# A change to a kernel

A Trainium2 kernel in raw Bass. Each change is traced through the code before it is run; then its result is given, and at the end why.

## The inputs

From the reference program:

~~~python
D_MODEL = 1024
BATCH = 1
SEQ = 256
DEPTH = 2
HEAD_DIM = 64
GROUP_W = D_MODEL // 4
MIX_W = 4 * GROUP_W
DIFF_HEADS = GROUP_W // HEAD_DIM
DIFF_QK_DIM = HEAD_DIM // 2
CONV_W = GROUP_W
CONV_KERNEL = 31
GMLP_HEADS = GROUP_W // HEAD_DIM
GMLP_W = GROUP_W
CHUNK = 128
FOX_HEADS = GROUP_W // HEAD_DIM
FOX_W = GROUP_W
D_FF = ((8 * D_MODEL // 3 + 127) // 128) * 128
Q_BLOCK = 128
N_MOD = 9
EPS = 1e-6
NEG_INF = -1e30
DIFF_Q0 = 0
DIFF_K0 = DIFF_Q0 + DIFF_HEADS * 2 * DIFF_QK_DIM
DIFF_V0 = DIFF_K0 + DIFF_HEADS * 2 * DIFF_QK_DIM
CONV0 = DIFF_V0 + DIFF_HEADS * HEAD_DIM
GMLP0 = CONV0 + 2 * CONV_W
FOX_Q0 = GMLP0 + 2 * GMLP_W
FOX_K0 = FOX_Q0 + FOX_W
FOX_V0 = FOX_K0 + FOX_W
FOX_F0 = FOX_V0 + FOX_W
IN_COLS = FOX_F0 + FOX_HEADS
HG_HEADS = 4
HG_DK = 128
HG_DV = 128
HG_WIDTH = HG_HEADS * HG_DK
HG_CHUNK = 64
AT_HEADS = 8
AT_KV_HEADS = 2
AT_HEAD_DIM = 64
AT_WIDTH = AT_HEADS * AT_HEAD_DIM
AT_KV_WIDTH = AT_KV_HEADS * AT_HEAD_DIM
WINDOW = 128
ATT_BLOCK = 128
def setup_inputs(seed=0):
    out = dict(first_inputs(seed))
    for name, value in second_inputs(seed + 1).items():
        if name != "x":
            out[name + "_2"] = value
    return out
def setup_inputs(seed=0):
    import zlib
    import numpy as np
    out = dict(_drawn_inputs(seed))
    spreads = {}
    factors = {'diff_qk_g': 5.321,
     'diff_out_g': 3.071,
     'conv_b': 4.621,
     'conv_norm_g': 3.65,
     'conv_norm_b': 8.0,
     'gmlp_norm_g': 7.01,
     'gmlp_norm_b': 8.0,
     'fox_qk_g': 8.0}
    for name, (base, spread) in spreads.items():
        noise = np.random.default_rng([zlib.crc32(name.encode()), seed]).standard_normal(out[name].shape)
        drawn = base * np.exp(spread * noise) if base else spread * noise
        out[name] = __import__('jax').numpy.asarray(drawn.astype(out[name].dtype))
    for name, factor in factors.items():
        out[name] = (out[name] * factor).astype(out[name].dtype)
    return out
~~~

## The kernel

This version passes the check below. Parts that the changes do not touch are left out, as marked.

~~~python
import math
from contextlib import ExitStack
import concourse.bass as bass
from concourse import mybir
ALU = mybir.AluOpType
ACT = mybir.ActivationFunctionType
AX = mybir.AxisListType
F32 = mybir.dt.float32
F32R = mybir.dt.float32r
BF16 = mybir.dt.bfloat16
I32 = mybir.dt.int32
U8 = mybir.dt.uint8
# ... lines 13 to 33 left out
def program(nc, x, c, ada_w, ada_b, norm_g, ffn1_w_in, ffn1_w_out, ffn2_w_in, ffn2_w_out, w_in, w_out,
# ... lines 35 to 39 left out
    S = x.shape[1]
# ... lines 41 to 45 left out
    CONVK = conv_w.shape[1]
# ... lines 47 to 50 left out
    with ExitStack() as ctx:
# ... lines 52 to 62 left out
        u8 = sb("u8", [P, 2048])
# ... lines 64 to 74 left out
        blk64 = sb("blk64", [P, P])
# ... lines 76 to 79 left out
        amask = sb("amask", [P, 384])
# ... lines 81 to 107 left out
        xs = u8[:, :].rearrange("p (a d) -> p a d", a=2)
        hid32 = u8[:, 0:512].rearrange("p (a f) -> p a f", a=2)
# ... lines 110 to 161 left out
        S1 = u8[:, 0:1536].rearrange("p (h k) -> p h k", h=4)
# ... lines 163 to 166 left out
        ps = ctx.enter_context(nc.psum_tensor("ps", [P, 8, 512], F32))
# ... lines 168 to 171 left out
        hi_done, lo_done, unit_used = sem("hi_done"), sem("lo_done"), sem("unit_used")
# ... lines 173 to 186 left out
        dve_step, pe_step, act_step, pool_step = sem("dve_step"), sem("pe_step"), sem("act_step"), sem("pool_step")
# ... lines 188 to 197 left out
        ms_ready, y_ready = sem("ms_ready"), sem("y_ready")
# ... lines 199 to 250 left out
        TAPS = 2 * CONVK
# ... lines 252 to 295 left out
        def _(sp):
# ... lines 297 to 317 left out
            for L in layers():
                for kind, j, k0 in parts(L.b):
                    n, l = L.sub(j), L.l
                    m = n + 1 if n < 5 else 0
                    if kind == "ffn":
# ... lines 323 to 341 left out
                        def group(i, two=None, odd=0):
                            tiles = m and two is not None
# ... lines 344 to 346 left out
                            if tiles:
                                tile_of(two, odd, 0)
                            gu(k0 + 3, 1, i * 256 + 256, i)
                            if tiles:
                                tile_of(two, odd, 1)
                            load(L, k0 + 4, whole(as2, k0 + 4, rows2(wd, l, i, GROUPS)), i)
                            if tiles:
# ... lines 354 to 372 left out
                    def tiles(i):
                        for q in (2 * i - 6, 2 * i - 5):
                            if 0 <= q < 24:
                                sp.wait_ge(adam_used, 24 * (m - 1) + q + 1)
                                sp.sem_inc(sp_waited, 1)
                                at = 3072 * (m % 3) + 1024 * (q % 3)
                                sp.dma_start(adam[:, q % 2, :], ada_chunks[(m // 3) * KC + q // 3, :, at:at + 1024]
                                             ).then_inc(adam_loaded[q % 2], 16)
                    if L.b == 0:
                        for i, (name, col, form) in enumerate(ZU1):
                            k = k0 + i
                            if form == "F":
                                with nc.allow_non_contiguous_dma(reason="four columns of forget logits"):
# ... lines 386 to 388 left out
                            tiles(i)
                        for g in range(4):
                            load(L, k0 + 11 + g, whole(as2, k0 + 11 + g, rows2(w_out, l, ORDER[g], 4)))
                            tiles(11 + g)
# ... lines 393 to 416 left out
        def seq(L, per, k):
            before = LAYERS * per[0] if L.b else 0
            return before + L.l * per[L.b] + k
        NZ = (len(ZU1), len(ZU2))
        ROUNDS, TURNS, OUTS, SQS = (3, 2), (2, 2), (4, 3), (4, 1)
# ... lines 422 to 427 left out
        u8h = [u8[:, 0:1024], u8[:, 1024:2048]]
        sq8h = [sq8[:, 0:1024], sq8[:, 1024:2048]]
        s0f = S0[:, :, :].rearrange("p h k -> p (h k)")
        s1f = u8[:, 0:1536]
# ... lines 432 to 450 left out
        def _(pe):
# ... lines 452 to 668 left out
            def turn(L, t, probs):
                pe.wait_ge(s["pnorm"], seq(L, TURNS, t + 1))
# ... lines 671 to 675 left out
            def values(L, t, v, pt, place):
                pe.wait_ge(s["pt"], seq(L, TURNS, t + 1))
# ... lines 678 to 682 left out
            def head_stat(L, e, q, m, src, dst):
                pe.wait_ge(s["sq"], seq(L, SQS, q + 1))
                for b in range(len(dst)):
                    ins = pe.matmul(dst[b], m[:, :], src[:, b * 512:b * 512 + 512], start=True, stop=True)
                ins.then_inc(ms_ready, 1)
# ... lines 688 to 731 left out
            def mix1(L, n, j, k0):
# ... lines 733 to 754 left out
                def att_scores(g):
                    if g:
                        pe.wait_ge(s["pt"], seq(L, TURNS, 1))
# ... lines 758 to 772 left out
                def branch(q, order):
                    wh, wl = as4(whi, (at + q) % 3), as4(wlo, (at + q) % 3)
                    split_ready(L, at + q)
                    for r, kcs in order:
                        for kc in kcs:
# ... lines 778 to 783 left out
                            if q == 0 and (r, kc) == (0, 2):
                                pe.wait_ge(s["o"], seq(L, OUTS, 2))
# ... lines 786 to 826 left out
                level(8)
                z(16)
                hgrn_values()
                turn(L, 1, SA)
                z(17)
                att_values(1)
                head_stat(L, 0, 0, ones_128, sq8, [ps[:, 2, :], ps[:, 3, :]])
                z(18)
                whole = [(r, range(4)) for r in range(4)]
                pe.wait_ge(s["o"], seq(L, OUTS, 1))
                branch(0, [(0, (0, 1)), (2, (0, 1)), (0, (2, 3)), (2, (2, 3)), (1, range(4)), (3, range(4))])
                pe.wait_ge(z_copied[1], l * NZ[1] + 19)
                branch(1, whole)
                pe.wait_ge(s["o"], seq(L, OUTS, 3))
                branch(2, whole)
                pe.wait_ge(s["att_read"], l + 1)
                branch(3, whole)
                project(0, 0)
                project(0, 1).then_inc(unit_used, 1)
                project(1, 0)
                project(1, 1).then_inc(unit_used, 1)
                project(2, 0)
                project(3, 0)
                project(2, 1).then_inc(unit_used, 1)
                project(3, 1).then_inc(unit_used, 1)
            def mix0(L, n, j, k0):
                l, m, at = L.l, n + 1, k0 + len(ZU1)
                def z(i):
                    unit_z(L, n, k0, i, ZU1[i][2])
                def halves(name):
                    return zt[name].rearrange("p (c t) -> p c t", c=2)
                def diff_scores(c):
                    dq, dk = halves("dq"), halves("dk")
                    if c == 0:
                        pe.wait_ge(s["diffqk"], l + 1)
                    else:
                        pe.wait_ge(s["scores_read"], seq(L, ROUNDS, 1))
                    scores(L, st, dq, lambda r, w, ch: dk[r:r + w, ch, :],
                           lambda h: (64 * (h % 2) + 32 * c, h // 2), 32)
                def taps(first, last):
                    for d in range(first, last):
                        ch, tap = divmod(d, CONVK)
                        if d == 0:
                            pe.wait_ge(s["conv_in"], l + 1)
                        pe.wait_ge(diag_ready, TAPS * l + d + 1)
                        pe.matmul(ps[:, PVB, ch * S:ch * S + S], diag[d % RING], ypad[:, ch, tap:tap + S],
                                  start=(tap == 0), stop=(tap == CONVK - 1)).then_inc(diag_used, 1)
                def attend(t, name, bank):
                    v = zt[name].rearrange("p (b e) -> p b e", b=2)
                    values(L, t, lambda h, b: v[:, b, 64 * h:64 * h + 64], PT1,
                           lambda h: ps[64 * (h % 2):64 * (h % 2) + 64, bank, (h // 2) * S:(h // 2) * S + S])
                def project(e, a):
                    k, u = at + e, ORDER[e]
                    split_ready(L, k)
                    wh, wl = as2(whi, k % 3), as2(wlo, k % 3)
                    t = slice(a * P, a * P + P)
                    for b in range(2):
                        for f in range(2):
                            ins = tok3(ps[:, accb(n, a) + b, :], xh[:, 2 * u + f, t], xl[:, 2 * u + f, t],
                                       wh[:, f, 512 * b:512 * b + 512], wl[:, f, 512 * b:512 * b + 512],
                                       start=(e == 0 and f == 0), stop=(e == 3 and f == 1), skip_group_check=True)
                        if e == 3 and not (a and b):
                            ins.then_inc(acc_done, 1)
                    return ins
                first_units(L, n, k0)
                z(2)
                z(3)
                z(4)
                z(5)
                pe.wait_ge(s["gv"], l + 1)
                v = zt["gv"].rearrange("p (b e) -> p b e", b=2)
                for h_ in range(4):
                    for b in range(2):
                        col = (h_ // 2) * S + b * P
                        ins = pe.matmul(ps[64 * (h_ % 2):64 * (h_ % 2) + 64, PVB, col:col + P],
                                        v[:, b, 64 * h_:64 * h_ + 64], wsT[:, 4 * l + h_, :], start=True, stop=True)
                ins.then_inc(s["gmix"], 1)
                head_stat(L, 0, 0, blk32, sq8, [ps[:, 6, :], ps[:, 7, :]])
                z(6)
                z(7)
# ... lines 907 to 929 stand in the diff
                cx, csq = halves("ca"), halves("cg")
                pe.wait_ge(s["conv_done"], 2 * l + 2)
                for ch in range(2):
                    ins = pe.matmul(ps[:, 0, 0:S], ones_d[:, :], cx[:, ch, :], start=(ch == 0), stop=(ch == 1))
                ins.then_inc(s["cmean"], 1)
                attend(1, "fv", PVB)
                pe.wait_ge(s["sq"], seq(L, SQS, 4))
                for ch in range(2):
                    ins = pe.matmul(ps[:, 0, S:2 * S], ones_d[:, :], csq[:, ch, :], start=(ch == 0), stop=(ch == 1))
                ins.then_inc(ms_ready, 1)
                project(0, 1).then_inc(unit_used, 1)
                modulation(m, 1)
                project(1, 1).then_inc(unit_used, 1)
                modulation(m, 2)
                pe.wait_ge(s["o"], seq(L, OUTS, 3))
                project(2, 0)
                modulation(m, 3)
                project(2, 1).then_inc(unit_used, 1)
                modulation(m, 4)
                pe.wait_ge(s["o"], seq(L, OUTS, 4))
                project(3, 0)
                modulation(m, 5)
                project(3, 1).then_inc(unit_used, 1)
            for L in layers():
                for kind, j, k0 in parts(L.b):
                    (ffn if kind == "ffn" else mix1 if L.b else mix0)(L, L.sub(j), j, k0)
        @block.scalar
        def _(act):
            act.dma_start(h[:, :, :], x.rearrange("b (a p) d -> p (b a) d", p=P)).then_inc(x_loaded, 16)
            act.dma_start(bias0[0:1, :], ada_b[0:1, 0:2048]).then_inc(bias_loaded, 16)
            st = Steps(act, act_step)
            act.wait_ge(c_loaded, 16)
            act.activation(condT[:, 1, :], condT[:, 0, :], ACT.Sigmoid).then_inc(act_setup, 1)
            def setup_kept_out():
                act.wait_ge(setup_turned, 1)
                for t, n in enumerate(STAGE_ROWS):
                    act.activation(prm[:, t * P:t * P + n], ps[:, 3, t * P:t * P + n], ACT.Copy)
                act.activation(wsT[:, :, :].rearrange("p h t -> p (h t)"),
                               ps[:, 4:6, :].rearrange("p b n -> p (b n)"), ACT.Copy).then_inc(setup_kept, 1)
            def setup_exps():
                act.wait_ge(s["lam"], 1)
                act.activation(lamb[:, 4:8], lamb[:, 0:4], ACT.Exp)
                act.activation(lbt[:, 2:4, :], lbt[:, 0:2, :], ACT.Exp).then_inc(act_setup, 1)
            def setup_log():
                act.wait_ge(s["lam"], 2)
                act.activation(lbt[:, 5, :], lbt[:, 4, :], ACT.Ln).then_inc(act_setup, 1)
            def hi(L, k, i=0):
                act.wait_ge(raw_loaded[k % 3], LOADED * L.turn(k, i) + LOADED)
                act.wait_ge(unit_used, L.unit(k, i) + 1)
                if L.b == 0 and unit_form(L, k) == "F":
                    act.activation(as8(whi, k % 3)[:, :, 0:4], as8(raw, k % 3)[:, :, 0:4],
                                   ACT.Copy).then_inc(hi_done, 1)
                else:
                    act.activation(whi[:, k % 3, :], raw[:, k % 3, :], ACT.Copy).then_inc(hi_done, 1)
            def used(L, k, i=0):
                act.wait_ge(unit_used, L.unit(k, i) + 4)
            def square(n, a, f):
                act.wait_ge(h_ready, 4 * (n - 1) + 2 * a + f + 1)
                if a and n in LAZY:
                    act.wait_ge(sq_ready, 4 * n + f + 1)
                act.activation(junk[:, f, :], h[:, a, 512 * f:512 * f + 512], ACT.Square, scale=ROOT_W ** 0.5 / 32,
                               accum_out=ssq[:, 2 * a + f:2 * a + f + 1]).then_inc(sq_ready, 1)
            def post_square(n, a, f, scale):
                acc_ready(act, n, a, f)
                if a:
                    act.wait_ge(ysq_ready, 4 * (n - 6) + f + 1)
                    if n < SUBS - 1:
                        act.wait_ge(sq_ready, 4 * (n + 1) + f + 1)
                act.activation(junk[:, f, :], ps[:, ACC + 2 * a + f, :], ACT.Square, scale=scale,
                               accum_out=psq[:, 2 * a + f:2 * a + f + 1]).then_inc(ysq_ready, 1)
            def upper_x(n, a, f):
                act.wait_ge(xt_done, 4 * n + 2 * a + f + 1)
                act.activation(xh[:, 4 * f:4 * f + 4, a * P:a * P + P],
                               ps[:, XT + f, :].rearrange("p (c t) -> p c t", c=4), ACT.Copy).then_inc(xh_ready, 1)
            def lower_x(n, a, f):
                act.wait_ge(rest_done, 4 * n + 2 * a + f + 1)
                act.activation(xl[:, 4 * f:4 * f + 4, a * P:a * P + P],
                               ps[:, XT + f, :].rearrange("p (c t) -> p c t", c=4), ACT.Copy).then_inc(x_ready, 1)
            def boundary(n, L, k0):
                post = n - 1 if n > 6 else None
# ... lines 1010 to 1172 left out
            def softmax(L, a, tile, sink=False):
                act.wait_ge(s["nmax"], seq(L, ROUNDS, a + 1))
                for qb in range(2):
                    for h in range(4):
                        seg = tile[:, h, P:3 * P] if qb else tile[:, h, 0:P]
                        c = 4 * qb + h
                        ins = act.activation(seg, seg, ACT.Exp, bias=nmx[:, c:c + 1], accum_out=ssum[:, c:c + 1])
                if sink:
                    ins = act.activation(sinke[:, :], sinke[:, :], ACT.Exp)
                ins.then_inc(s["probs"], 1)
            def turned_out(L, t, pt):
                act.wait_ge(s["pturned"], seq(L, TURNS, t + 1))
                if t:
                    act.wait_ge(s["pv"], seq(L, TURNS, 1))
# ... lines 1187 to 1189 left out
            def mix1(L, n, j, k0):
# ... lines 1191 to 1252 left out
                softmax(L, 0, SA, sink=True)
# ... lines 1254 to 1262 left out
                act.wait_ge(s["pv"], seq(L, TURNS, 1))
# ... lines 1264 to 1266 left out
                softmax(L, 1, SA, sink=True)
# ... lines 1268 to 1280 left out
                act.activation(sq8h[0], hf, ACT.Square).then_inc(s["sq"], 1)
                turned_out(L, 1, PTA)
                copy(17)
                hi(L, k0 + 20)
                rs(st, L.event(0), sq8h[1], hstat)
                used(L, k0 + 18)
                act.wait_ge(s["pv"], seq(L, TURNS, 2))
                act.activation(xo(6, 8), ps[:, 4, :], ACT.Copy).then_inc(s["outh"], 1)
                copy(18)
                hi(L, k0 + 21)
                copied(L, 18)
                ga = GA[:, 0:8, :].rearrange("p c t -> p (c t)")
                act.activation(ga, ga, ACT.Sigmoid).then_inc(s["gates"], 1)
                hi(L, k0 + 22)
                act.wait_ge(s["hfin"], l + 1)
                act.activation(xo(0, 4), hf, ACT.Copy).then_inc(s["outh"], 1)
                hi(L, k0 + 23)
                hi(L, k0 + 24)
                mixed(0)
                hi(L, k0 + 25)
                mixed(1)
                hi(L, k0 + 26)
                hi(L, k0 + 27)
            def mix0(L, n, j, k0):
                l, m = L.l, n + 1
                def copy(i, func=ACT.Copy):
                    used(L, k0 + i)
                    w = S if ZU1[i][2] == "F" else 2 * S
                    act.activation(Z[:, i, 0:w], ps[:, i % 2, 0:w], func).then_inc(z_copied[0], 1)
                copy(0)
                hi(L, k0 + 3)
                copy(1)
                hi(L, k0 + 4)
                copy(2)
                copied(L, zi["gv"])
                act.activation(zt["cg"], zt["gv"], ACT.Square).then_inc(s["gu_sq"], 1)
                act.wait_ge(s["gu_t"], 2 * l + 1)
                act.activation(zt["cg"], zt["cg"], ACT.Sigmoid, scale=-GELU_B).then_inc(s["gu_e"], 1)
                hi(L, k0 + 5)
                copy(3)
                act.wait_ge(s["fx"], l + 1)
                f, w = zt["f"][0:4, 0:S], zt["f"][0:4, S:2 * S]
                st(act.activation(w, f, ACT.Abs))
                st(act.activation(w, w, ACT.Exp, scale=-1.0))
                act.activation(w, w, ACT.Ln, bias=ones_col[0:4, 0:1]).then_inc(s["fl"], 1)
                hi(L, k0 + 6)
                copy(4)
                hi(L, k0 + 7)
                copy(5)
                copied(L, zi["dk"])
                act.activation(sq8h[0], Z[:, zi["dq"]:zi["dq"] + 2, :].rearrange("p a n -> p (a n)"),
                               ACT.Square).then_inc(s["sq"], 1)
                rs(st, L.event(0), sq8h[1], stat2)
                hi(L, k0 + 8)
                copy(6)
                hi(L, k0 + 9)
                act.wait_ge(s["gv"], l + 1)
                copy(7, ACT.Sigmoid)
                hi(L, k0 + 10)
                copy(8)
                softmax(L, 0, S0)
                hi(L, k0 + 11)
                copy(9)
                copied(L, zi["fk"])
                act.activation(sq8h[0], Z[:, zi["fq"]:zi["fq"] + 2, :].rearrange("p a n -> p (a n)"),
                               ACT.Square).then_inc(s["sq"], 1)
                softmax(L, 1, S1)
                act.wait_ge(s["conv_in"], l + 1)
                rs(st, L.event(1), zca, stat2)
                hi(L, k0 + 12)
                copy(10)
                copied(L, zi["gu"])
                act.wait_ge(s["scores"], seq(L, ROUNDS, 2))
                act.activation(zt["dq"], zt["gu"], ACT.Square).then_inc(s["gu_sq"], 1)
                turned_out(L, 0, PT1)
                act.wait_ge(s["gu_t"], 2 * l + 2)
                act.activation(zt["dq"], zt["dq"], ACT.Sigmoid, scale=-GELU_B).then_inc(s["gu_e"], 1)
                act.wait_ge(s["gu"], l + 1)
                act.activation(xo(4, 6), zt["gu"], ACT.Copy).then_inc(s["outh"], 1)
                act.wait_ge(s["pv"], seq(L, TURNS, 1))
                act.wait_ge(s["foxqk"], l + 1)
                act.activation(u8[:, 1536:2048], ps[:, 7, :], ACT.Square).then_inc(s["sq"], 1)
                rs(st, L.event(2), sq8[:, 1536:2048], ps[:, 6, :])
                softmax(L, 2, S1)
                act.wait_ge(s["dout"], l + 1)
                act.activation(xo(0, 2), s0f[:, 1024:1536], ACT.Copy).then_inc(s["outh"], 1)
                act.wait_ge(diag_used, TAPS * (l + 1))
                for ch in range(2):
                    act.activation(zt["ca"][:, ch * S:ch * S + S], ps[:, PVB, ch * S:ch * S + S], ACT.Identity,
                                   bias=prm[:, CB + 2 * l + ch:CB + 2 * l + ch + 1]).then_inc(s["conv_done"], 1)
                hi(L, k0 + 13)
                turned_out(L, 1, PT1)
                act.wait_ge(s["craw"], l + 1)
                act.activation(zt["cg"], zt["ca"], ACT.Square, scale=2.0).then_inc(s["sq"], 1)
                rs(st, L.event(3), nrm[:, 0, :], ps[:, 0, S:2 * S])
                act.wait_ge(s["pv"], seq(L, TURNS, 2))
                act.activation(xo(6, 8), ps[:, PVB, :], ACT.Copy).then_inc(s["outh"], 1)
                summed(m, 0)
                hi(L, k0 + 14)
                summed(m, 1)
                act.wait_ge(s["cy"], 2 * l + 1)
                act.activation(zt["cg"], zt["ca"], ACT.Sigmoid).then_inc(s["cexp"], 1)
                act.wait_ge(s["cy"], 2 * l + 2)
                act.activation(xo(2, 4), zt["ca"], ACT.Copy).then_inc(s["outh"], 1)
                hi(L, k0 + 15)
                summed(m, 4)
                summed(m, 5)
            first()
            for L in layers():
                for kind, j, k0 in parts(L.b):
                    n = L.sub(j)
                    if n:
                        boundary(n, L, k0)
                    (ffn if kind == "ffn" else mix1 if L.b else mix0)(L, n, j, k0)
            boundary(SUBS, None, 0)
        @block.vector
        def _(dve):
            tt, ts, stt = dve.tensor_tensor, dve.tensor_scalar, dve.scalar_tensor_tensor
            st = Steps(dve, dve_step)
            dve.drain().then_inc(lo_done, 3)
            dve.memset(ones_d[:, :], 1.0 / D)
            dve.memset(ones_128[:, :], 1.0 / P)
            dve.memset(ones_col[:, :], 1.0)
            dve.memset(ones_row[:, :], 1.0)
            dve.memset(epsc[:, :], EPS)
            dve.memset(zerow[:, :], 0.0)
            dve.drain().then_inc(ones_ready, 1)
            st(dve.memset(blk64[:, :], 0.0))
            for g in range(2):
                dve.memset(blk64[64 * g:64 * g + 64, 64 * g:64 * g + 64], 1.0 / 64)
            st(dve.memset(blk32[:, :], 0.0))
            for g in range(4):
                dve.memset(blk32[32 * g:32 * g + 32, 32 * g:32 * g + 32], 1.0 / 32)
            dve.memset(la[:, 0, :], NEG)
            st(dve.memset(l1[:, 0, :], 0.0))
            def root(w, low, high, eps):
                m, y, t = w[:, 0:1], w[:, 1:2], w[:, 2:3]
                st(stt(m, low, ROOT_W * eps, high, ALU.add, ALU.add))
                st(ts(y.bitcast(I32), m.bitcast(I32), -0.5, ROOT_MAGIC, ALU.mult, ALU.add))
                st(stt(t, y, y, m, ALU.mult, ALU.mult))
                st(stt(y, t, -1.5 * ROOT_S, y, ALU.add, ALU.mult))
                st(stt(t, y, y, m, ALU.mult, ALU.mult))
                st(stt(t, t, -2.5 / ROOT_S ** 4, t, ALU.add, ALU.mult))
                st(stt(y, t, 1.875 / ROOT_S, y, ALU.add, ALU.mult))
                return y
            dve.wait_ge(consts_ready, 1)
            ts(minus[:, :], ident[:, :], -1.0, None, ALU.mult).then_inc(minus_ready, 1)
            def ada_first(ks):
                for k in ks:
                    dve.wait_ge(ada0_loaded[k % 3], 16 * (k // 3 + 1))
                    if not k:
                        ts(acc[:, 0:2048], adaf[:, 0], condT[:, 2, 0:1], None, ALU.mult).then_inc(ada0_used, 1)
                        continue
                    dve.wait_ge(ada0_used, k)
                    for c in [slice(0, 2048)] if k < KC - 1 else [slice(512 * q, 512 * q + 512) for q in (2, 3, 0, 1)]:
                        stt(acc[:, c], adaf[:, k % 3, c], condT[:, 2, k:k + 1], acc[:, c], ALU.mult,
                            ALU.add).then_inc(ada0_used, 1)
            def first_root(a):
                dve.wait_ge(sq_ready, 2 * a + 2)
                root(rstat[:, a, :], ssq[:, 2 * a:2 * a + 1], ssq[:, 2 * a + 1:2 * a + 2], EPS)
            dve.wait_ge(act_setup, 1)
            st(tt(condT[:, 2, :], condT[:, 1, :], condT[:, 0, :], ALU.mult))
            ada_first(range(1))
            first_root(0)
            ada_first(range(1, KC))
            dve.wait_ge(ada0_used, KC + 3)
            dve.drain().then_inc(adam_used, 2)
            dve.drain().then_inc(adag_used, 1)
            first_root(1)
# ... lines 1450 to 1625 left out
            def ffn(L, n, j, k0):
# ... lines 1627 to 1656 left out
                def group(i, two=None, odd=0):
                    tiles = m and two is not None
                    lo(L, k0 + 4, i)
                    if tiles:
# ... lines 1661 to 1664 left out
                    if tiles:
                        ada(m, 3 * odd + 1, two)
                    product(i + 1, 1)
                    if tiles:
# ... lines 1669 to 1716 left out
            def logits(L, st, a, tile, mask, scale, g=None):
                dve.wait_ge(s["scores"], seq(L, ROUNDS, a + 1))
                stt(tile[:, :, 0:P], sc0, scale, mask[:, 0:P].unsqueeze(1).to_broadcast([P, 4, P]), ALU.mult, ALU.add)
                stt(tile[:, :, P:3 * P], sc1, scale, mask[:, P:3 * P].unsqueeze(1).to_broadcast([P, 4, 2 * P]),
                    ALU.mult, ALU.add).then_inc(s["scores_read"], 1)
                dve.wait_ge(s["scores_read"], seq(L, ROUNDS, a + 1))
                if g is not None:
                    for h in range(4):
                        ins = stt(tile[:, h, :], dist[:, :], -(2.0 ** -(4 * g + h + 1)), tile[:, h, :], ALU.mult, ALU.add)
                    st(ins)
                dve.tensor_reduce(mx[:, 0:4], tile[:, :, 0:P], AX.X, ALU.max)
                st(dve.tensor_reduce(mx[:, 4:8], tile[:, :, P:3 * P], AX.X, ALU.max))
                if g is not None:
                    sk = sinkb[:, bass.ds(L.l * 8 + 4 * g, 4)].unsqueeze(1).to_broadcast([P, 2, 4])
                    m2 = mx[:, :].rearrange("p (b h) -> p b h", b=2)
                    st(tt(m2, m2, sk, ALU.max))
                    tt(sinke[:, :].rearrange("p (b h) -> p b h", b=2), sk, m2, ALU.subtract)
                ts(nmx[:, :], mx[:, :], -1.0, None, ALU.mult).then_inc(s["nmax"], 1)
            def sums_of(L, st, a, g=None):
                dve.wait_ge(s["probs"], seq(L, ROUNDS, a + 1))
# ... lines 1737 to 1743 left out
            def rest_out(L, n, c0, c1, src):
                dve.wait_ge(s["outh"], seq(L, OUTS, n))
                tt(xl[:, c0:c1, :].rearrange("p c t -> p (c t)"), src,
                   xh[:, c0:c1, :].bitcast(F32).rearrange("p c t -> p (c t)"), ALU.subtract).then_inc(s["o"], 1)
# ... lines 1748 to 1756 left out
            def mix1(L, n, j, k0):
# ... lines 1758 to 1853 left out
                logits(L, st, 0, SA, wmask, 0.125, 0)
# ... lines 1855 to 1870 left out
                dve.wait_ge(s["pturned"], seq(L, TURNS, 1))
                logits(L, st, 1, SA, wmask, 0.125, 1)
                dve.wait_ge(s["outh"], seq(L, OUTS, 1))
# ... lines 1874 to 1885 left out
                rest_out(L, 2, 6, 8, ps[:, 4, :])
# ... lines 1887 to 1891 left out
                rest_out(L, 3, 0, 4, hf)
# ... lines 1893 to 1904 left out
            def mix0(L, n, j, k0):
                l, m = L.l, n + 1
                ca2 = zt["ca"].rearrange("p (c t) -> p c t", c=2)
                def tiles(first, last):
                    for q in range(first, last):
                        ada(m, q)
# ... lines 1911 to 1914 left out
                def head_norm(e, y, gains, names, done):
                    newton(st, L.event(e), stat2, y, u8h[1], u8h[0])
                    for i, name in enumerate(names):
                        ins = stt(zt[name], zt[name], gains[:, 2 * l + i:2 * l + i + 1], u8[:, 512 * i:512 * i + 512],
# ... lines 1919 to 1921 left out
                tiles(0, 2)
                lo(L, k0 + 3)
                tiles(2, 4)
                lo(L, k0 + 4)
                v = zt["gv"].rearrange("p (b e) -> p b e", b=2)
                gelu_in(1, zt["gv"], zt["cg"])
                tiles(4, 5)
                dve.wait_ge(s["gu_e"], 2 * l + 1)
                st(tt(zt["gv"], zt["gv"], zt["cg"], ALU.mult))
                for b in range(2):
                    ins = dve.bn_stats(lnst[:, b, :], v[:, b, :])
                st(ins)
                dve.sem_inc(dve_waited, 1)
                for b in range(2):
                    ins = dve.bn_aggr(lnmv[:, b, :], lnst[:, b, :])
                st(ins)
                mm, y, tmp, half = (lnr[:, i, :] for i in range(4))
                st(ts(mm, lnmv[:, :, 1], EPS, None, ALU.add))
                ts(y.bitcast(I32), mm.bitcast(I32), -0.5, MAGIC, ALU.mult, ALU.add)
                st(ts(half, mm, -0.5, None, ALU.mult))
                for _ in range(3):
                    st(tt(tmp, y, y, ALU.mult))
                    st(tt(tmp, tmp, half, ALU.mult))
                    st(stt(y, tmp, 1.5, y, ALU.add, ALU.mult))
                for b in range(2):
                    ins = ts(v[:, b, :], v[:, b, :], lnmv[:, b, 0:1], y[:, b:b + 1], ALU.subtract, ALU.mult)
                st(ins)
                st(tt(v, v, ngb[:, 0, l:l + 1, :].to_broadcast([P, 2, 256]), ALU.mult))
                tt(v, v, ngb[:, 1, l:l + 1, :].to_broadcast([P, 2, 256]), ALU.add).then_inc(s["gv"], 1)
                tiles(5, 6)
                lo(L, k0 + 5)
                copied(L, zi["f"])
                f, w = zt["f"][0:4, 0:S], zt["f"][0:4, S:2 * S]
                ts(f, f, fb[0:4, l:l + 1], None, ALU.add).then_inc(s["fx"], 1)
                tiles(6, 8)
                dve.wait_ge(s["fl"], l + 1)
                st(stt(f, f, 0.0, w, ALU.min, ALU.subtract))
                dve.tensor_tensor_scan(gcum[0:4, 0, 0:P], ones_row[0:4, :], f[:, 0:P], 0.0, ALU.mult, ALU.add)
                st(dve.drain())
                st(dve.tensor_tensor_scan(gcum[0:4, 0, P:S], ones_row[0:4, :], f[:, P:S], gcum[0:4, 0, P - 1:P],
                                          ALU.mult, ALU.add))
                ts(gcum[0:4, 1, :], gcum[0:4, 0, :], -1.0, None, ALU.mult).then_inc(s["foxcum"], 1)
                lo(L, k0 + 6)
                tiles(8, 10)
                lo(L, k0 + 7)
                dve.wait_ge(s["gmix"], l + 1)
                tg = zt["gv"].rearrange("p (c b t) -> p c b t", c=2, b=2)
                mg = ps[:, PVB, :].rearrange("p (c b t) -> p c b t", c=2, b=2)
                for b in range(2):
                    ins = tt(tg[:, :, b, :], mg[:, :, b, :], bsb[:, l, :, :], ALU.add)
                ins.then_inc(s["gmixed"], 1)
                tiles(10, 12)
                head_norm(0, sq8h[1], diffg, ("dq", "dk"), "diffqk")
                lo(L, k0 + 8)
                tiles(12, 14)
                lo(L, k0 + 9)
                copied(L, zi["cg"])
                dve.memset(ypad[:, :, 0:CONVK - 1], 0.0)
                tt(ypad[:, :, CONVK - 1:], ca2, zt["cg"].rearrange("p (c t) -> p c t", c=2),
                   ALU.mult).then_inc(s["conv_in"], 1)
                logits(L, st, 0, S0, amask, 32 ** -0.5)
                tiles(14, 16)
                lo(L, k0 + 10)
                sums_of(L, st, 0)
                (a, ra), (b, rb) = scaled(S0)
                tt(a, a, ra, ALU.mult)
                st(tt(b, b, rb, ALU.mult))
                logits(L, st, 1, S1, amask, 32 ** -0.5)
                tiles(16, 18)
                lo(L, k0 + 11)
                sums_of(L, st, 1)
                st(ts(rsum[:, :], rsum[:, :], lamb[:, l + 8:l + 9], None, ALU.mult))
                (a, ra), (b, rb) = scaled(S1)
                tt(a, a, ra, ALU.mult)
                st(tt(b, b, rb, ALU.mult))
                tt(s0f, s0f, s1f, ALU.subtract).then_inc(s["pnorm"], 1)
                dve.wait_ge(s["pnorm"], seq(L, TURNS, 1))
                head_norm(1, zca, foxg, ("fq", "fk"), "foxqk")
                lo(L, k0 + 12)
                gelu_in(2, zt["gu"], zt["dq"])
                tiles(18, 20)
                dve.wait_ge(s["gu_e"], 2 * l + 2)
                st(tt(zt["gu"], zt["gu"], zt["dq"], ALU.mult))
                tt(zt["gu"], zt["gu"], zt["gv"], ALU.mult).then_inc(s["gu"], 1)
                rest_out(L, 1, 4, 6, zt["gu"])
                logits(L, st, 2, S1, amask, 1.0)
                tiles(20, 21)
                dve.wait_ge(s["pturned"], seq(L, TURNS, 1))
                newton(st, L.event(2), ps[:, 6, :], sq8[:, 1536:2048], s0f[:, 0:512], s0f[:, 512:1024])
                stt(s0f[:, 1024:1536], ps[:, 7, :], dog[:, l:l + 1], s0f[:, 512:1024], ALU.mult,
                    ALU.mult).then_inc(s["dout"], 1)
                tiles(21, 22)
                sums_of(L, st, 2)
                (a, ra), (b, rb) = scaled(S1)
                tt(a, a, ra, ALU.mult)
                tt(b, b, rb, ALU.mult).then_inc(s["pnorm"], 1)
                rest_out(L, 2, 0, 2, s0f[:, 1024:1536])
                tiles(22, 24)
                lo(L, k0 + 13)
                dve.wait_ge(s["cmean"], l + 1)
                mean = ps[:, 0, 0:S].unsqueeze(1).to_broadcast([P, 2, S])
                stt(ca2, mean, -4.0, ca2, ALU.mult, ALU.add).then_inc(s["craw"], 1)
                newton(st, L.event(3), ps[:, 0, S:2 * S], nrm[:, 0, :], nrm[:, 1, :], nrm[:, 2, :])
                st(tt(ca2, ca2, nrm[:, 2, :].unsqueeze(1).to_broadcast([P, 2, S]), ALU.mult))
                for ch in range(2):
                    ins = ts(ca2[:, ch, :], ca2[:, ch, :], prm[:, CG + 2 * l + ch:CG + 2 * l + ch + 1],
                             prm[:, CN + 2 * l + ch:CN + 2 * l + ch + 1], ALU.mult, ALU.add)
                ins.then_inc(s["cy"], 1)
                rest_out(L, 3, 6, 8, ps[:, PVB, :])
                lo(L, k0 + 14)
                dve.wait_ge(s["cexp"], l + 1)
                tt(zt["ca"], zt["ca"], zt["cg"], ALU.mult).then_inc(s["cy"], 1)
                rest_out(L, 4, 2, 4, zt["ca"])
                summed(m, 2)
                summed(m, 3)
                lo(L, k0 + 15)
            first()
            for L in layers():
                for kind, j, k0 in parts(L.b):
                    n = L.sub(j)
                    if n:
                        boundary(n, L, k0)
                    (ffn if kind == "ffn" else mix1 if L.b else mix0)(L, n, j, k0)
            boundary(SUBS, None, 0)
        @block.gpsimd
        def _(pool):
            st = Steps(pool, pool_step)
            def until(sem_, value):
                pool.wait_ge(sem_, value)
                pool.sem_inc(pool_waited, 1)
            pool.dma_start(gain[:, :], norm_g[0, 0:1].rearrange("o d -> (o d)").partition_broadcast(P)
                           ).then_inc(gain_loaded, 16)
            st(pool.memset(ident[:, :], 0.0))
            st(pool.affine_select(out=ident[:, :], in_=ident[:, :], compare_op=ALU.not_equal, fill=1.0, base=0,
                                  pattern=[[-1, P]], channel_multiplier=1))
            st(pool.memset(amask[:, :], 0.0))
            for at in (0, 2 * P):
                st(pool.affine_select(out=amask[:, at:at + P], in_=amask[:, at:at + P], compare_op=ALU.is_ge,
                                      fill=NEG, base=0, pattern=[[-1, P]], channel_multiplier=1))
            st(pool.memset(tri, 1.0))
            st(pool.affine_select(out=tri, in_=tri, compare_op=ALU.is_ge, fill=0.0, base=0, pattern=[[1, P]],
                                  channel_multiplier=-1))
            pool.drain().then_inc(consts_ready, 1)
            st(pool.memset(accg, 0.0))
            pool.dma_start(accg[0:1, :], ada_b[0:1, 2048:3072]).then_inc(accg_init, 16)
            def start_sums(n):
                m = n + 1
                pool.wait_ge(mod_summed, SUMS[m])
                st(pool.memset(acc[:, :], 0.0))
                pool.dma_start(acc[0:1, :], ada_b[m // 3:m // 3 + 1, 3072 * (m % 3):3072 * (m % 3) + 3072]
                               ).then_inc(acc_init, 16)
            def next_gain(n):
                until(xs_ready, 4 * n + 4)
                m = n + 1
                b, l, j = m // 6, (m // 3) % 2, m % 3
                src = norm_gains_2[l, 2 * j:2 * j + 1] if b else norm_g[l, j:j + 1]
                pool.dma_start(gain[:, :], src.rearrange("o d -> (o d)").partition_broadcast(P)
                               ).then_inc(gain_loaded, 16)
                if b:
                    pool.dma_start(gate[:, m % 2, :],
                                   norm_gains_2[l, 2 * j + 1:2 * j + 2].rearrange("o d -> (o d)").partition_broadcast(P)
                                   ).then_inc(gate_loaded, 16)
            def diagonals(l):
                for d in range(TAPS):
                    ch, tap = divmod(d, CONVK)
                    if d >= RING:
                        pool.wait_ge(diag_used, TAPS * l + d - (RING - 1))
                    w = prm[:, CW + 62 * l + 2 * tap + ch:CW + 1 + 62 * l + 2 * tap + ch]
                    pool.tensor_scalar(diag[d % RING], ident[:, :], w, 0.0, ALU.mult, ALU.add).then_inc(diag_ready, 1)
            def late_consts():
                st(pool.memset(wmask[:, :], 0.0))
                for at in (0, 2 * P):
                    st(pool.affine_select(out=wmask[:, at:at + P], in_=wmask[:, at:at + P], compare_op=ALU.is_ge,
                                          fill=NEG, base=0, pattern=[[-1, P]], channel_multiplier=1))
                st(pool.affine_select(out=wmask[:, P:2 * P], in_=wmask[:, P:2 * P], compare_op=ALU.is_gt, fill=NEG,
                                      base=0, pattern=[[1, P]], channel_multiplier=-1))
                st(pool.iota(iot2[:, 0:P], pattern=[[-1, P]], base=0, channel_multiplier=1))
                st(pool.iota(iot2[:, P:3 * P], pattern=[[-1, 2 * P]], base=P, channel_multiplier=1))
                st(pool.tensor_copy(dist[:, :], iot2[:, 0:3 * P]))
                st(pool.iota(iot2[:, 0:P], pattern=[[0, P]], base=0, channel_multiplier=1))
                st(pool.iota(iot2[:, P:2 * P], pattern=[[1, P]], base=0, channel_multiplier=0))
# ... lines 2103 to 2132 left out
~~~

## The check

Each version is built for the chip and then run in the instruction-level simulator with its race detector on. The run must end, and the outputs must be finite and agree with the reference within bounds. A version can fail by a data race, a semaphore race, a deadlock, NaN or inf, wrong values, a read of memory that it has not written, or a refusal by the build. The simulator fills memory that was never written with NaN and refuses most reads of bytes that still belong to an earlier tile.

## Change 1, to the kernel above

~~~diff
--- before.py
+++ after.py
@@ -907,23 +907,26 @@
                 diff_scores(0)
                 z(8)
                 diff_scores(1)
-                taps(0, 8)
+                taps(0, 11)
                 z(9)
                 head_stat(L, 1, 1, blk64, sq8, [ps[:, 6, :], ps[:, 7, :]])
-                taps(8, 16)
+                taps(11, 22)
                 z(10)
                 turn(L, 0, S0)
-                taps(16, 24)
+                taps(22, 30)
                 pe.wait_ge(s["foxqk"], l + 1)
                 attend(0, "dv", 7)
+                taps(30, 38)
                 pe.wait_ge(s["foxcum"], l + 1)
                 fq, fk = halves("fq"), halves("fk")
                 scores(L, st, fq, lambda r, w, c: fk[r:r + w, c, :], lambda h: (64 * (h % 2), h // 2), 64, True)
+                taps(38, 52)
                 head_stat(L, 2, 2, blk64, u8[:, 1536:2048], [ps[:, 6, :]])
-                taps(24, TAPS)
-                pe.wait_ge(s["o"], seq(L, OUTS, 2))
+                taps(52, TAPS)
+                pe.wait_ge(s["o"], seq(L, OUTS, 1))
                 project(0, 0)
                 turn(L, 1, S1)
+                pe.wait_ge(s["o"], seq(L, OUTS, 2))
                 project(1, 0)
                 pe.wait_ge(z_copied[0], l * NZ[0] + 11)
                 modulation(m, 0)
~~~

### Trace

1. Hunk by hunk.
   - Taps: the splits 0-8, 8-16, 16-24, 24-62 become 0-11, 11-22, 22-30, 30-38, 38-52, 52-62. They touch `ps[:, PVB]`, `diag[d % RING]`, `ypad`, `diag_ready` and `diag_used`. The last three groups now surround `scores` and `head_stat(L, 2, 2, ...)`.
   - Before `project(0, 0)`: the wait on `s["o"]` drops from `seq(L, OUTS, 2)` to `seq(L, OUTS, 1)`.
   - Before `project(1, 0)`: a new wait on `seq(L, OUTS, 2)`, placed after `turn(L, 1, S1)`. `project` touches `xh`, `xl`, `whi`, `wlo` and PSUM banks `accb(n, 0)` and the next one.

2. Are all taps issued once and in order? CONVK = 31, so TAPS = 62. The ranges 0-11, 11-22, 22-30, 30-38, 38-52 and 52-62 join without a gap. Tap 0 has start; tap 30 (d = 30, stop) is now first of the fourth group; d = 31 starts ch 1. That start clears the bits of the whole bank, but ch 0 has finished by then and its data stays. The count is still 62.

3. Can the ring block? Pool waits for `diag_used >= 62*l + d - (RING-1)` before writing slot `d % RING`, so d = RING needs only tap 0 done. PE at tap d waits for `diag_ready >= 62*l + d + 1`. For l = 0, d = 30 this is 31, and Pool needs only taps up to 30 - RING. RING is left out, but each side needs only earlier taps, whatever its value. `taps(30, 38)` waits for nothing that follows it on PE, so no cycle appears here.

4. Does a tap collide in PVB? The earlier reader is the `gmixed` add, ahead of `conv_in` on VectorE, and d == 0 waits for `conv_in`. ACT's next read waits for `diag_used` 62(l+1). `attend(0, "dv", 7)` writes bank 7, not PVB. The moved taps are ordered by those lines.

5. Are the operands of `project(0, 0)` ready at o = 1? `rest_out(L, 1, 4, 6, zt["gu"])` finishes chunks 4-5, which is u = 2; `rest_out(L, 2, 0, 2, ...)` finishes u = 0. ORDER is left out. If ORDER[0] is 2, the data is complete; the later waits 3 and 4 fit an order 2, 0, 3, 1. This part stays conditional.

6. What else did o = 2 cover? VectorE's order is `rest_out` 1, `logits(L, st, 2, S1, ...)`, `newton` over `ps[:, 6, :]`, `dout` from `ps[:, 7, :]`, `sums_of`, `pnorm`, `rest_out` 2. So o = 2 came after the round-3 scores were read and after banks 6 and 7 were read. o = 1 comes before all of these.

7. Which banks can `accb(n, 0)` name, its definition being left out? First place the scores.
   - `z(8)` fills bank 0 right after `diff_scores(0)`, and `z(9)` fills bank 1 after `diff_scores(1)`, with no wait for the score read visible at either place.
   - Taps fill PVB, and `head_stat` fills 6 and 7, in the same stretch; its `sq` wait comes from a square that ACT issues before `softmax(L, 1, S1)`.
   - `sc0` (4*128 = 512 fp32) and `sc1` (4*256 = 1024 fp32) need three banks. They therefore occupy 2-5 less PVB, if PVB is one of those.

8. The pair for `project(0, 0)` must hold an open sum until `project(3, 0)`. Bank 0 is excluded, because `cmean` writes it with start in between. PVB is excluded, because ACT still has the convolution to read and `attend(1, "fv", PVB)` overwrites it. Left are bank 1, the score banks and 6, 7. Two banks from that set include at least one score bank, or bank 6 or 7.

9. Does another wait order PE after those reads? PE before `project(0, 0)`: `scores` round 3, taps, `head_stat` (waits `sq` 3), taps, o = 1, then `split_ready` for k0+11.
   - `sq` 3 is ACT's square after `pv` 1 and `foxqk`; before it ACT waits for `gu`, not for `scores_read` 3.
   - `lo(L, k0 + 11)` precedes `logits` 2 on VectorE, and `hi(L, k0 + 11)` precedes `softmax(L, 1, S1)`.
   - `diag_ready` comes from Pool, which waits only for PE there.

   None implies `scores_read` 3 or `dout`.

10. First trip, l = 0: once o = 1 arrives, PE may write the accumulator bank while `stt(tile[:, :, 0:P], sc0, ...)` reads round 3, or while `newton` and `dout` read 6 and 7. The Trainium skill's PSUM page says that a TensorE write and another engine's access in one bank and quadrant collide, with no hardware arbitration. The new wait for o = 2 stands after `project(0, 0)` and does not help it.

11. `turn(L, 1, S1)` waits for `pnorm` 2, which is incremented after `dout` on VectorE. It is at least ordered behind those reads by VectorE's strict queue and closes without the moved wait.

12. Weighing: the taps hold. The lowered wait leaves `project(0, 0)`'s PSUM writes unordered with VectorE's reads of round-3 scores or of banks 6 and 7, on every layout the printed lines allow. Wrong values could follow, but the race detector should meet the unordered pair first. The forecast is a data race.

Verdict before the run: it fails with a data race (chance of passing: 8 in 100).

### Result

The version failed with a data race.

~~~text
PsumBankConflict: PSUM bank conflict (core 0): PE WRITE(ps) and the earlier Activation READ(ps) both use PSUM bank 6, partitions 0-31, and nothing orders them: the earlier instruction is Activation instruction #165 and engine PE is only synchronized with Activation instructions through #164.
Prior Instruction I-9731 : ACT Activation wait:S[ms_ready]>=3 out=[dt.float32@sq8_set+1536:[[2048, 128], [1, 512]]] in=[dt.float32@ps_set+3072:[[4096, 128], [1, 512]], dt.float32@epsc_set:[[1, 128], [1, 1]], 1, 0] func=ActivationFunctionType.Ln  update:S[act_step]++1
Current Instruction I-2591 :  PE Matmult wait:S[lo_done]>=48 out=[dt.float32@ps_set+3072:[[4096, 128], [1, 512]]] in=[dt.float32r@whi_set+4096:[[6144, 128], [1, 512]], dt.float32r@xl_set+1024:[[2048, 128], [1, 128]]] start_tensor_calc=True stop_tensor_calc=False tile_size=(128, 128) tile_position=(0, 0) 
~~~

## Trying a fix

Step 10 found this fault: `project(0, 0)` writes bank 6 (`ps_set+3072`) behind only o = 1, while Activation's #165, the `Ln` of `rs(st, L.event(2), ...)`, reads it. A wait for `dout` must cover that read, `newton`, and the read of bank 7; o = 1 covers `xl_set+1024`, chunk 4.

~~~diff
--- before.py
+++ after.py
@@ -924,4 +924,5 @@
                 head_stat(L, 2, 2, blk64, u8[:, 1536:2048], [ps[:, 6, :]])
                 taps(52, TAPS)
+                pe.wait_ge(s["dout"], l + 1)
                 pe.wait_ge(s["o"], seq(L, OUTS, 1))
                 project(0, 0)
~~~

`dout` is incremented once per layer, by VectorE's read of bank 7, behind `newton`, which likely waits for the result of Activation's `rs`. Both banks are then free. The wait cannot close a cycle that o = 2 did not close there before, since `dout` precedes it. `pnorm` 2 still guards `turn(L, 1, S1)`, and o = 2 guards `project(1, 0)`. The remaining risk is a left-out bank use that o = 2 also covered. Chance of passing: 86 in 100.

The patched version passed the check.

The run confirms that, with `dout` awaited, the check finds no conflict; it was not run on a chip. The patch cures the fault. `project(0, 0)` gives up its overlap with round 3's `logits`, `newton` and `dout`, and the wait for o = 1 becomes redundant. "Behind only o = 1" is too strong: `split_ready` waits there too. Step 10 found the lowered wait and named bank 6, but only VectorE's reads of it, not Activation's. That `newton` waits for `rs` is a guess at left-out lines.

## Why change 1 failed

The deciding rule is the message's: PE's write and ACT's read of one PSUM bank need an order. Before the change, o = 2 supplied it: `rest_out` 2 waits for `outh`, raised by ACT's copy behind its `Ln`; that copy waits for `dout`, behind VectorE's reads. The Trainium skill's PSUM page says that an overlapping ScalarE read mostly returns wrong data, so a chip run can give wrong values too.

The trace in hindsight. The forecast was right. Step 9 decided it, with step 10: no wait that PE passes before `project(0, 0)` implies that the readers of its bank are done once o = 1 suffices.

Steps 6, 9, 10 and 12 count only VectorE's reads as the ones left unordered (the round-3 scores, `newton` and `dout`); the message reports ACT's `Ln` of bank 6, which the trace does not list.

The message settles step 5: chunk 4 makes ORDER[0] equal to 2. It narrows step 8: the first bank is 6, the second likely 7, so the score-bank branch of step 10 likely drops. Steps 5, 7 and 8 leaned on left-out `ORDER`, `accb`, `unit_z` and `scores`. The patched version keeps o = 1 and the regrouped taps, and awaits `dout` as well.

To carry over. When a semaphore wait before a matmul is lowered because its operands are ready sooner, list every read and write by another engine, ScalarE's too, in the PSUM bank and quadrants the matmul writes, that the old value also ordered. Each one needs some other order against the matmul.
